# A change to a kernel

A Trainium2 kernel in raw Bass. Each change is traced through the code before it is run; then its result is given, and at the end why.

## The inputs

From the reference program:

~~~python
D_MODEL = 1024
BATCH = 1
SEQ = 128
DEPTH = 2
DEC_BATCH = 1
DEC_SEQ = 1024
PAST_LEN = 128
GRID_W = 64
EPS = 1e-6
N_BRANCH = 3
FN_WIDTH = D_MODEL // 4
FN_GROUPS = 4
POOL_WINDOWS = (2, 4, 8, 16)
POOL_WIDTH = D_MODEL // 4
POOL_GC = POOL_WIDTH // len(POOL_WINDOWS)
N_HEADS = 8
QK_NOPE = D_MODEL // 16
QK_ROPE = D_MODEL // 32
V_DIM = D_MODEL // 16
Q_RANK = D_MODEL // 4
KV_RANK = D_MODEL // 8
ATT_WIDTH = N_HEADS * V_DIM
ROPE_THETA = 10000.0
Q_BLOCK = 128
IN_SIZES = (FN_WIDTH, FN_WIDTH, POOL_WIDTH, POOL_WIDTH, Q_RANK, KV_RANK, QK_ROPE, ATT_WIDTH, N_BRANCH * D_MODEL)
IN_WIDTH = sum(IN_SIZES)
kernel_name = "hybrid_fourier_pool_mla_diffusion_step"
_drawn_inputs = setup_inputs
def setup_inputs(seed: int = 0) -> dict:
    key = jax.random.key(seed)
    ks = jax.random.split(key, 24)
    f32 = jnp.float32
    def nrm(k, shape, s):
        return jax.random.normal(k, shape, f32) * s
    return {
        'x_prompt': nrm(ks[0], (BATCH, SEQ, D_MODEL), 1.0),
        'x_sample': nrm(ks[1], (DEC_BATCH, DEC_SEQ, D_MODEL), 1.0),
        'cache_ckv': nrm(ks[2], (DEC_BATCH, DEPTH, PAST_LEN, KV_RANK), 1.0),
        'cache_krope': nrm(ks[3], (DEC_BATCH, DEPTH, PAST_LEN, QK_ROPE), 1.0),
        'c': nrm(ks[4], (DEC_BATCH, D_MODEL), 1.0),
        'c_ctx': nrm(ks[5], (D_MODEL,), 1.0),
        'norm_g': 1.0 + nrm(ks[6], (DEPTH, D_MODEL), 0.02),
        'w_mod': nrm(ks[7], (DEPTH, D_MODEL, 3 * D_MODEL), 0.5 * D_MODEL ** -0.5),
        'b_mod': nrm(ks[8], (DEPTH, 3 * D_MODEL), 0.01),
        'w_in': nrm(ks[9], (DEPTH, D_MODEL, IN_WIDTH), D_MODEL ** -0.5),
        'pool_w': nrm(ks[10], (DEPTH, len(POOL_WINDOWS), POOL_GC, POOL_GC), POOL_GC ** -0.5),
        'pool_scale': 1.0 + nrm(ks[11], (DEPTH, POOL_WIDTH), 0.02),
        'q_norm_g': 1.0 + nrm(ks[12], (DEPTH, Q_RANK), 0.02),
        'w_q_up': nrm(ks[13], (DEPTH, Q_RANK, N_HEADS * (QK_NOPE + QK_ROPE)), Q_RANK ** -0.5),
        'kv_norm_g': 1.0 + nrm(ks[14], (DEPTH, KV_RANK), 0.02),
        'w_kv_up': nrm(ks[15], (DEPTH, KV_RANK, N_HEADS * (QK_NOPE + V_DIM)), KV_RANK ** -0.5),
        'w_br_a': nrm(ks[16], (DEPTH, FN_WIDTH, D_MODEL), FN_WIDTH ** -0.5),
        'w_br_b': nrm(ks[17], (DEPTH, POOL_WIDTH, D_MODEL), POOL_WIDTH ** -0.5),
        'w_br_c': nrm(ks[18], (DEPTH, ATT_WIDTH, D_MODEL), ATT_WIDTH ** -0.5),
        'w_out': nrm(ks[19], (DEPTH, D_MODEL, D_MODEL), D_MODEL ** -0.5),
        'final_norm_g': 1.0 + nrm(ks[20], (D_MODEL,), 0.02),
    }
def setup_inputs(seed=0):
    import zlib
    import numpy as np
    out = dict(_drawn_inputs(seed))
    spreads = {}
    factors = {'cache_ckv': 8.0,
     'cache_krope': 8.0,
     'norm_g': 2.944,
     'b_mod': 3.979,
     'pool_scale': 8.0,
     'q_norm_g': 8.0,
     'w_q_up': 2.746,
     'kv_norm_g': 2.918,
     'final_norm_g': 2.947}
    for name, (base, spread) in spreads.items():
        noise = np.random.default_rng([zlib.crc32(name.encode()), seed]).standard_normal(out[name].shape)
        drawn = base * np.exp(spread * noise) if base else spread * noise
        out[name] = __import__('jax').numpy.asarray(drawn.astype(out[name].dtype))
    for name, factor in factors.items():
        out[name] = (out[name] * factor).astype(out[name].dtype)
    return out
~~~

## The kernel

This version passes the check below. Parts that the changes do not touch are left out, as marked.

~~~python
import numpy as np
from concourse import mybir
from concourse.alu_op_type import AluOpType as ALU
F32 = mybir.dt.float32
F32R = mybir.dt.float32r
ACT = mybir.ActivationFunctionType
AX = mybir.AxisListType
P = 128
D = 1024
DEPTH = 2
SEQ = 128
LAT = 1024
PAST = 128
TOK = LAT + SEQ
TT = TOK // P
KF = D // P
CH = 384
NCH = TOK // CH
CT = CH // P
HEADS = 8
NOPE, ROPE, VDIM = 64, 32, 64
QR, KVR = 256, 128
KEYS = LAT + PAST + SEQ
KS = KEYS // P
EPS = 1e-6
GRID_W = 64
WINDOWS = (2, 4, 8, 16)
COL_AIN, COL_AZ, COL_BIN, COL_BZ, COL_Q, COL_KV, COL_CZ, COL_G = 0, 256, 512, 768, 1024, 1280, 1440, 1952
LATENT = QR + KVR + 32
TOK_UNITS = tuple((COL_AIN + P * i, P) for i in range(2)) + tuple((COL_Q + P * i, min(P, LATENT - P * i)) for i in range(4))
FEAT_COLS = tuple(COL_BIN + P * i for i in range(2)) + tuple(COL_AZ + P * i for i in range(2)) \
    + tuple(COL_BZ + P * i for i in range(2)) + tuple(COL_CZ + P * i for i in range(4))
PAD = 8
SAMPLE0, PROMPT0, POOLW = PAD, PAD + LAT + 2 * PAD, LAT + SEQ + 4 * PAD
KVW = 224
def make_tables():
    n = np.arange(P)
    def cs(r, length, scale):
        ang = 2 * np.pi * ((n[:, None] * (8 * n[None, :] + r)) % length) / length if length == LAT \
            else 2 * np.pi * ((n[:, None] * n[None, :]) % length) / length
        return np.cos(ang) * scale, np.sin(ang) * scale
# ... lines 42 to 62 left out
    half = ROPE // 2
# ... lines 64 to 69 left out
    sign = np.tile(np.r_[-np.ones(8), np.ones(8)], 2)
# ... lines 71 to 78 left out
        rows = slice(64 * (g % 2), 64 * (g % 2) + 64)
# ... lines 80 to 88 left out
    def add(layer, name, first, banks, count):
        phases.append(((layer, name), first, banks, count))
# ... lines 91 to 122 left out
GATE_ROWS = 17
BRANCH_TILES = ((0, 2), (2, 4), (4, 8))
LATER = [(0, m) for m in range(16, 24)] + [(l, m) for l in range(1, DEPTH) for m in range(24)]
OUT_COLS = ((0, 256), (256, 640), (640, 1024))
OUT_TILES = ((4, 6), (0, 3), (3, 6))
OUT_DEST = (0, 1, 2, 3, 4, 5, 0, 1)
NORM_IN_OUT = {5: (0, 0, 3), 6: (0, 3, 6), 7: (0, 6, 8)}
NORM_IN_ROWS = {1: 1, 4: 2}
def later(u):
    units = 3 * KF - 2
    return range(len(LATER) * min(u, units) // units, len(LATER) * min(u + 1, units) // units)
def later_item(n):
    n0 = later(GATE_ROWS)[0]
    return ("later", n) if n < n0 else ("last", n - n0)
TILES = HEADS * TT
GROUPS = 5
K_CHUNKS = ((0, 512), (512, 1024), (1024, 1280))
def parts(m):
    return 1 if m % TT == 8 else 3
def score_item(m, c):
    h, j = divmod(m, TT)
    return h * (3 * TT - 2) + 3 * j + c
STEPS = TILES + 3
PE_STEP = (("turn", 0), ("score", 0), ("mix", 0), ("turn", 1), ("score", 1), ("mix", 1),
           ("turn", 2), ("score", 2), ("mix", 2))
DVE_STEP = (("beside", 0), ("unmix", 0), ("low", 0), ("sum", 0), ("max", 0), ("low", 1),
            ("max", 1), ("low", 2))
GATE_STEPS = (TILES - TT + 2, TILES - TT + 4)
BESIDE_STEPS = (1, 2, 3, 4, 5, 6)
def mix_slots(s):
    slots = [None, None, None]
    h, j = divmod(s, TT)
    if j in (3, 5, 7) and h < HEADS:
        slots[1], slots[2] = (h, (j - 3) // 2, (0, 1)), (h, (j - 3) // 2, (2, 3, 4))
    if j in (4, 6, 8) and h < HEADS:
        slots = [(h, (j - 4) // 2, (5,)), (h, (j - 4) // 2, (6, 7)), (h, (j - 4) // 2, (8,))]
    if h and j == 0:
        slots[1], slots[2] = (h - 1, 3, (0, 1)), (h - 1, 3, (2, 3, 4))
    if h and j == 1:
        slots = [(h - 1, 3, (5,)), (h - 1, 3, (6, 7)), (h - 1, 3, (8,))]
    if h and j == 2:
        slots[1] = (h - 1, 4, (0,))
    return slots
VALUE_PARTS = ((0, 9), (9, 10))
def new_values(s):
    h, j = divmod(s, TT)
    return (h // 2, j - 1) if h % 2 == 0 and 0 < h < HEADS and j in (1, 2) else None
def turned(m, c):
    if not 0 <= m < TILES:
        return None
    if parts(m) == 3:
        return c
    return 0 if c == 2 else None
def mixed_in(s):
    for slot in mix_slots(s):
        if slot and (slot[2][-1] == 8 or slot[1] == 4):
            return slot[:2]
    return None
def beside(s):
    h, j = divmod(s, TT)
    if j in BESIDE_STEPS and h + 1 < HEADS:
        n = BESIDE_STEPS.index(j)
        return [("qk"[n // 3], h + 1, n % 3)]
    return []
def attention_items():
    order = [(kind, 0, i) for kind in "kq" for i in range(3)]
    for s in range(STEPS):
        if 1 <= s <= TILES:
            order += [("t", s - 1, g) for g in range(parts(s - 1))]
        order += beside(s)
    return {key: n for n, key in enumerate(order)}
def hybrid_step(nc, x_prompt, x_sample, cache_ckv, cache_krope, c, c_ctx, norm_g, w_mod, b_mod, w_in,
# ... lines 195 to 199 left out
        def __init__(self, start, size):
            self.at, self.end = start, start + size
        def put(self, name, shape, dt=F32):
            t = nc.alloc_sbuf_tensor_at(name, [P] + shape, dt, offset=self.at)
            self.at += (4 * int(np.prod(shape)) + 31) // 32 * 32
            assert self.at <= self.end, name
            return t
# ... lines 207 to 212 left out
    def region(name):
        return Region(*starts[name])
# ... lines 215 to 225 left out
    XB = r.put("branch_high_ab", [2, TOK], F32R)
# ... lines 227 to 233 left out
    mixed_out = r.put("mixed_out", [2 * P])
# ... lines 235 to 254 left out
    BR = region("br").put("branch", [KF, TOK])
    BS = region("br").put("branch_split", [KF, TOK], F32R)
# ... lines 257 to 264 left out
    XH = r.put("xn_high", [KF, TOK], F32R)
    XL = r.put("xn_low", [KF, TOK], F32R)
    r = region("xy")
    qhatT = r.put("qhatT", [2, TOK], F32R)
    V = r.put("values", [KS, HEADS * VDIM])
# ... lines 270 to 276 left out
    XR = r.put("spectrum", [2, 2, 6, P])
    H = region("r2").put("rows", [TT, D])
    Y = region("r2").put("merged", [KF, TOK])
# ... lines 280 to 286 left out
    PT = r.put("probsT", [2, 2, 9, 2 * P], F32R)
# ... lines 288 to 290 left out
    U = r.put("dft_u", [8, 256])
# ... lines 292 to 320 left out
    PS = nc.alloc_psum_tensor("ps", [P, 8, 512], F32)
    sems = {}
    def S(name):
        if name not in sems:
            sems[name] = nc.alloc_semaphore(name)
        return sems[name]
    bank_full = [S(f"bank_full{b}") for b in range(8)]
    bank_free = [S(f"bank_free{b}") for b in range(8)]
    raw_in = [S(f"raw_in{s}") for s in range(4)]
    SMALL = 16 * 13
    attn = attention_items()
    def item(l, phase, n):
        first, banks, start = plan[(l, phase)]
        return first + n % banks, start[n % banks] + n // banks
    def pe_takes(pe, l, phase, n):
        b, use = item(l, phase, n)
        if use:
            pe.wait_ge(bank_free[b], use)
        return b
    def filled(eng, l, phase, n):
        b, use = item(l, phase, n)
        eng.wait_ge(bank_full[b], use + 1)
        return b
    def read_out(eng, l, phase, n):
        b, use = item(l, phase, n)
        eng.wait_ge(bank_free[b], use + 1)
    units = []
    unit_at = {}
    def unit(key, srcs, split, release):
        unit_at[key] = len(units)
        units.append((srcs, split, release))
# ... lines 352 to 355 left out
    def split_unit(key, srcs, dest, release):
        nonlocal n_split
        unit(key, srcs, n_split, None)
        split_plan.append((unit_at[key], dest, last_in.get(dest)))
        last_in[dest] = release
        n_split += 1
    def wcols(w, l, c0, width=P):
        return w[l].rearrange("(k p) n -> p k n", p=P)[:, :, c0:c0 + width]
# ... lines 364 to 390 left out
        arrived_at.append(arrivals[n % 4])
    def split_dest(d):
        if d >= 6:
            return wlat[:, :, :, P * (d - 6):min(P * (d - 5), LATENT)]
        return bs[:, 4 + d if d < 2 else d - 2]
    def raw_unit(n):
        if n in in_place:
            return ws_raw[:, in_place[n], 1]
        return raw[:, n % 4, :, 0:units[n][0][0][2].shape[-1]]
    split_no = {u: k for k, (u, _, _) in enumerate(split_plan)}
    split_k = {key: split_no[n] for key, n in unit_at.items() if n in split_no}
    def turned_place(m, gg, part):
        h, j = divmod(m, TT)
        if j == 8:
            return PTp[:, part:part + 1, :]
        return PT[:, (j // 2) % 2, part, 3 * gg:3 * gg + 3, (j % 2) * P:(j % 2) * P + P]
    def pair_values(pair, k0, k1):
        return V[:, k0:k1, pair * P:(pair + 1) * P].rearrange("p k (h v) -> p k h v", h=2)
    def sums_place(m):
        j = m % TT
        return rinvTp[:] if j == 8 else rinvT[:, (j // 2) % 2, (j % 2) * P:(j % 2) * P + P]
    def arrived(eng, n):
        eng.wait_ge(raw_in[n % 4], arrived_at[n])
    def load_units(sp, lo, hi):
        for n in range(lo, hi):
            srcs = units[n][0]
            if n >= 4:
                _, k, release = units[n - 4]
                if k is not None:
                    sp.wait_ge(S("split_low"), k + 1)
                elif len(release) == 1:
                    sp.wait_ge(S("mod_sum"), release[0])
                else:
                    filled(sp, *release)
            for k0, k1, src in srcs:
                sp.dma_start(raw_unit(n)[:, k0:k1, :], src).then_inc(raw_in[n % 4], 16)
    def load_branch(sp, l, u):
        b3, j = divmod(u, KF)
        k0, k1 = BRANCH_TILES[b3]
        sp.dma_start(wbr[:, u % 2, 0:k1 - k0, :], wcols((w_br_a, w_br_b, w_br_c)[b3], l, j * P))\
            .then_inc(S(f"branch_in{u % 2}"), 16)
    def branch_high(k):
        return XB[:, k % 2, :] if k < 4 else BS[:, k - 4, :]
    def rows_arrived(eng, ch, times):
        eng.wait_ge(S(f"rows_in{ch}"), 16 * CT * times)
    def low_done(eng, n):
        eng.wait_ge(S("xn_low_even"), (n + 1) // 2)
        if n // 2:
            eng.wait_ge(S("xn_low_odd"), n // 2)
    Y_PIECES = [(ch, j) for ch in range(NCH) for j in range(KF - 1)] + [(ch, KF - 1) for ch in range(NCH)]
    def y_low_done(eng, l, ch):
        eng.wait_ge(S("y_low"), NCH * KF * l + (18, 22, 24)[ch])
    def cond_parts(c):
        return [(0, 0, CH)] if (c + 1) * CH <= LAT else [(0, 0, LAT - c * CH), (1, LAT - c * CH, CH)]
# ... lines 445 to 456 left out
        def load_rows(t):
            sp.dma_start(H[:, t, :], xs[:, t, :] if t < 8 else x_prompt[0]).then_inc(S(f"rows_in{t // CT}"), 16)
# ... lines 459 to 506 left out
            def back(full, parked, k0, k1, name, ch=None):
                sl = slice(0, TOK) if ch is None else slice(ch * CH, (ch + 1) * CH)
                sp.dma_start(full[:, k0:k1, sl].bitcast(F32), parked[:, k0:k1, sl]).then_inc(S(name), 16)
# ... lines 510 to 553 left out
    def _(act):
        a = nc.scalar
        def split_high(key):
            k = split_k[key]
            n, dest, free_after = split_plan[k]
            arrived(act, n)
            if free_after:
                filled(act, *free_after)
            a.activation(split_dest(dest)[:, 0], raw_unit(n), ACT.Copy).then_inc(S("split_high"), 1)
        def squares(l, ch, out=xhat):
            if l and out is not xhat:
# ... lines 565 to 577 left out
        def roots(l, ch):
            act.wait_ge(S("mean_sq"), l * NCH + ch + 1)
            a.activation(root[:], ssq[:], ACT.Sqrt).then_inc(S("roots"), 1)
        def norm_values(l, ch, f0, f1):
            for f in range(f0, f1):
# ... lines 583 to 589 left out
                for i, (cond, c0, c1) in enumerate(parts):
                    ins = a.activation(vtmp[:, n % 3, c0:c1], PS[:, b, c0:c1], ACT.Identity,
                                       bias=modT[:, l % 2, f, cond:cond + 1], scale=scaleT[:, f, cond:cond + 1])
                    if i == len(parts) - 1:
                        ins.then_inc(bank_free[b], 1)
        read_out(act, 0, "vec", 0)
        for cond in range(2):
# ... lines 597 to 603 left out
        for l in range(DEPTH):
# ... lines 605 to 609 left out
            for p in range(2):
                for t in range(TT):
# ... lines 612 to 619 left out
                    else:
                        s = t if t < 8 else 9
                        a.activation(qlat[:, t, :], PS[:, b, 0:QR], ACT.Copy)
                        ins = a.activation(kvk[:, s, 0:LATENT - QR], PS[:, b, QR:LATENT], ACT.Copy)
                    ins.then_inc(bank_free[b], 1)
                    if p == 0 and t + 1 in NORM_IN_ROWS:
                        norm_values(l, NORM_IN_ROWS[t + 1], 0, KF)
# ... lines 627 to 633 left out
            for u in range(10):
# ... lines 635 to 639 left out
                if u == 9:
                    filled(act, l, "pool", 5)
                    act.wait_ge(S("small_in"), SMALL * (l + 1))
                    a.activation(wkv_high[:], wkv[:], ACT.Copy).then_inc(S("wkv_high"), 1)
                for ch in range(NCH):
                    b = filled(act, l, "feat", 3 * u + ch)
# ... lines 646 to 651 left out
                    else:
# ... lines 653 to 655 left out
                        ins = a.activation(BR[:, i, ch * CH:(ch + 1) * CH], PS[:, b, 0:CH], ACT.Silu)
                    ins.then_inc(bank_free[b], 1)
            for n in range(4):
                b = filled(act, l, "turn", n)
                w = min(CH, KEYS - CH * n)
                a.activation(ckvT[:, CH * n:CH * n + w], PS[:, b, 0:w], ACT.Copy).then_inc(S("latent_high"), 1)
            act.wait_ge(S("parked"), 16 * 6 * (l + 1))
            for n in range(6):
                b = filled(act, l, "turn", 4 + n)
                kt, ch = n // 3, n % 3
                a.activation(qhatT[:, kt, ch * CH:(ch + 1) * CH], PS[:, b, 0:CH], ACT.Copy).then_inc(S("latent_high"), 1)
            for s in range(KS):
                b = filled(act, l, "val", s)
                a.activation(V[:, s, :], PS[:, b, :], ACT.Copy).then_inc(bank_free[b], 1)
            a.activation(wkv_split[:, :, NOPE:P], wkv_high[:, :, 0:NOPE].bitcast(F32), ACT.Copy).then_inc(S("wkv_kept"), 1)
            for n in range(12):
                b = filled(act, l, "seq", n)
                a.activation(XR[:, n % 2, :, n // 2, :], PS[:, b, 0:256].rearrange("p (c m) -> p c m", c=2),
                             ACT.Copy).then_inc(bank_free[b], 1)
            for n in range(4):
                b = filled(act, l, "turn", 10 + n)
                w = min(CH, KEYS - CH * n)
                a.activation(kT[NOPE:, 0, 0, CH * n:CH * n + w], PS[NOPE:, b, 0:w], ACT.Copy).then_inc(S("kr_high"), 1)
            def exps(m, c):
                if c == 0:
                    act.wait_ge(S("negmax"), l * TILES + m + 1)
                    if m >= 2:
                        filled(act, l, "attn", attn[("t", m - 2, parts(m - 2) - 1)])
                n = score_item(m, c)
                b = filled(act, l, "score", n)
                w = CH if parts(m) == 3 else P
                a.activation((P0, P1)[m % 2][:, c * CH:c * CH + w], PS[:, b, 0:w], ACT.Exp,
                             bias=negmax[:, m % 2:m % 2 + 1], accum_out=partsum[:, m % 2, c:c + 1])\
                    .then_inc(bank_free[b], 1)
            def turned_high(m, gg):
                h, j = divmod(m, TT)
# ... lines 692 to 694 left out
                if gg == 0:
                    if j < 8 and h * 4 + j // 2 >= 2:
                        hh, gr = divmod(h * 4 + j // 2 - 2, 4)
                        filled(act, l, "mixed", hh * GROUPS + gr)
                    if j == 8 and h:
                        filled(act, l, "mixed", h * GROUPS - 1)
                n = parts(m)
                ins = a.activation(turned_place(m, gg, 0), PS[:, b, 0:n * P].rearrange("p (k c) -> p k c", k=n), ACT.Copy)
                if gg == n - 1:
                    if j < 8 and j % 2 == 0 and h * 4 + j // 2 >= 2:
                        hh, gr = divmod(h * 4 + j // 2 - 2, 4)
                        act.wait_ge(S("gated"), (l * HEADS + hh) * GROUPS + gr + 1)
                    if j == 8 and h:
                        act.wait_ge(S("gated"), (l * HEADS + h) * GROUPS)
                    ins = a.activation(sums_place(m), PS[:, b, CH:CH + P], ACT.Copy)
                ins.then_inc(S("pt_high"), 1)
            def lift(hh, gr):
                G = hh * GROUPS + gr
                w = 2 * P if gr < 4 else P
                b = filled(act, l, "mixed", G)
                if l * HEADS * GROUPS + G:
                    act.wait_ge(S("gated"), l * HEADS * GROUPS + G)
                rows = slice(VDIM * (hh % 2), VDIM * (hh % 2) + VDIM)
                lows = slice(VDIM * (1 - hh % 2), VDIM * (1 - hh % 2) + VDIM)
                a.activation(mixed_out[rows, 0:w], PS[lows, b, 0:w], ACT.Copy).then_inc(S("lifted"), 1)
            def beside_high(kind, h, i):
                if kind == "q":
                    sl = slice(i * CH, (i + 1) * CH)
                    read_out(act, l, "attn", attn[(kind, h, i)])
                    if h >= 2 and i == 0:
                        filled(act, l, "score", (h - 1) * (3 * TT - 2) - 1)
                    a.activation(qT[:, h % 2, 0, sl], qtmp[:, i % 2, :], ACT.Copy).then_inc(S("q_high"), 1)
                elif kind == "k":
                    b = filled(act, l, "attn", attn[(kind, h, i)])
                    c0, c1 = K_CHUNKS[i]
                    a.activation(kT[0:NOPE, h % 2, 0, c0:c1], PS[0:NOPE, b, 0:c1 - c0], ACT.Copy)\
                        .then_inc(S("k_high"), 1)
            def values_high(pair, part):
                k0, k1 = VALUE_PARTS[part]
                if pair:
                    filled(act, l, "mixed", 2 * pair * GROUPS - 2 + part)
                else:
                    for n in (KS - 2, KS - 1):
                        read_out(act, l, "val", n)
                    filled(act, l, "seq", 11)
                a.activation(vh[:, k0:k1, 0:4:3, :], pair_values(pair, k0, k1), ACT.Copy).then_inc(S("v_high"), 1)
            for i in range(3):
                beside_high("k", 0, i)
# ... lines 743 to 766 left out
            def branch_tile_high(k):
                a.activation(branch_high(k), BR[:, k, :], ACT.Copy).then_inc(S("br_high"), 1)
            def branch_weights_high(u):
                k0, k1 = BRANCH_TILES[u // KF]
                act.wait_ge(S(f"branch_in{u % 2}"), 16 * (l * 3 * KF // 2 + u // 2 + 1))
                a.activation(wbr_high[:, u % 2, 0:k1 - k0, :], wbr[:, u % 2, 0:k1 - k0, :], ACT.Copy)\
                    .then_inc(S("wbr_high"), 1)
# ... lines 774 to 777 left out
            def y_high(ch, j):
                sl = slice(ch * CH, (ch + 1) * CH)
                if ch == 0 and j == 0:
                    act.wait_ge(S("y_sum"), 48 * l + 45)
                if j == KF - 1:
                    act.wait_ge(S("y_sum"), 48 * l + 45 + ch + 1)
                a.activation(XH[:, j, sl], Y[:, j, sl], ACT.Copy).then_inc(S("y_high"), 1)
            for n in range(24):
                if n == KF:
# ... lines 787 to 799 left out
                for ch in range(NCH):
                    b = filled(act, l, "gate", 3 * n + ch)
                    if 3 * n + ch >= 3:
                        read_out(act, l, "branch", 3 * n + ch - 3)
                    a.activation(sig[:, ch, :], PS[:, b, 0:CH], ACT.Sigmoid).then_inc(bank_free[b], 1)
                    if n == 23:
                        if ch == NCH - 1:
# ... lines 807 to 833 left out
    def _(pool):
        g = nc.gpsimd
        def split_low(key):
            k = split_k[key]
            n, dest, _ = split_plan[k]
            pool.wait_ge(S("split_high"), k + 1)
            d = split_dest(dest)
            g.tensor_tensor(d[:, 1], raw_unit(n), d[:, 0].bitcast(F32), ALU.subtract).then_inc(S("split_low"), 1)
        def norm_low(l, ch, f0=0, f1=KF):
            for f in range(f0 + f0 % 2, f1, 2):
                n = l * NCH * KF + ch * KF + f
                pool.wait_ge(S("xn_high"), n + 1)
                sl = slice(ch * CH, (ch + 1) * CH)
                g.tensor_tensor(XL[:, f, sl], vtmp[:, (ch * KF + f) % 3, :], XH[:, f, sl].bitcast(F32),
                                ALU.subtract).then_inc(S("xn_low_even"), 1)
# ... lines 849 to 852 left out
        for l in range(DEPTH):
# ... lines 854 to 887 left out
            def own_done():
                for name, value in done.items():
                    if value:
                        pool.wait_ge(S(name), value)
            def values_low(pair, part):
                own_done()
                done["v_ready"] += 1
                pool.wait_ge(S("v_high"), l * HEADS + 2 * pair + part + 1)
                k0, k1 = VALUE_PARTS[part]
                g.tensor_tensor(vh[:, k0:k1, 1:3, :], pair_values(pair, k0, k1), vh[:, k0:k1, 0:4:3, :].bitcast(F32),
                                ALU.subtract).then_inc(S("v_ready"), 1)
            def q_low(h, i):
                own_done()
                done["q_low"] += 1
                pool.wait_ge(S("q_high"), (l * HEADS + h) * 3 + i + 1)
                sl = slice(i * CH, (i + 1) * CH)
                g.tensor_tensor(qT[:, h % 2, 1, sl], qtmp[:, i % 2, :], qT[:, h % 2, 0, sl].bitcast(F32), ALU.subtract)\
                    .then_inc(S("q_low"), 1)
            def gated(hh, gr):
                own_done()
                done["gated"] += 1
                G = hh * GROUPS + gr
# ... lines 910 to 917 left out
                read_out(pool, l, "mixed", G)
                g.tensor_tensor(x, mixed_out[rows, 0:w], x, ALU.mult).then_inc(S("gated"), 1)
            pool.wait_ge(S("wkv_high"), l + 1)
            g.tensor_tensor(wkv_split[:], wkv[:], wkv_high[:].bitcast(F32), ALU.subtract).then_inc(S("wkv_low"), 1)
# ... lines 922 to 946 left out
            def branch_weights_low(u):
                k0, k1 = BRANCH_TILES[u // KF]
                pool.wait_ge(S("wbr_high"), l * 3 * KF + u + 1)
                g.tensor_tensor(wbr_low[:, u % 2, 0:k1 - k0, :], wbr[:, u % 2, 0:k1 - k0, :],
                                wbr_high[:, u % 2, 0:k1 - k0, :].bitcast(F32), ALU.subtract).then_inc(S("wbr_low"), 1)
            def merged(u, ch):
                q = 3 * (u - KF) + ch
                sl = slice(ch * CH, (ch + 1) * CH)
                read_out(pool, l, "branch", 3 * u + ch)
                if u < 2 * KF:
                    read_out(pool, l, "branch", 3 * (u - KF) + ch)
                else:
                    pool.wait_ge(S("y_sum"), 48 * l + q - 23)
                g.tensor_tensor(Y[:, u % KF, sl], Y[:, u % KF, sl], prod[:, q % 2, :], ALU.add).then_inc(S("y_sum"), 1)
# ... lines 961 to 989 left out
    def _(dve):
        v = nc.vector
        def norm_factors(l, ch):
            gch = l * NCH + ch
            dve.wait_ge(S("squares"), CT * (gch + 1))
            v.tensor_scalar(ssq[:], ssq[:], 1.0 / D, EPS, ALU.mult, ALU.add).then_inc(S("mean_sq"), 1)
            dve.wait_ge(S("roots"), gch + 1)
            v.reciprocal(rinv[:], root[:]).then_inc(S("rinv"), 1)
            dve.wait_ge(S("rinv"), gch + 1)
        def norm_rows(ch):
            for tt in range(CT):
                v.tensor_scalar(xhat[:, tt, :], H[:, ch * CT + tt, :], rinv[:, tt:tt + 1], None, ALU.mult)\
                    .then_inc(S("xhat"), 1)
        def final_rows(ch):
            norm_factors(DEPTH, ch)
            if ch == 0:
                dve.wait_ge(S("final_in"), 16)
            for tt in range(CT):
                t = ch * CT + tt
                v.scalar_tensor_tensor(H[:, t, :], H[:, t, :], rinv[:, tt:tt + 1], finalB[:], ALU.mult,
                                       ALU.mult).then_inc(S("y_rows"), 1)
        def norm_dve(l, ch, f0=0, f1=KF):
            for f in range(f0, f1):
                n = ch * KF + f
                read_out(dve, l, "norm", n)
                if l and f == 0:
                    filled(dve, l - 1, "out", 2 * TT + ch * CT + CT - 1)
                sl = slice(ch * CH, (ch + 1) * CH)
                v.tensor_copy(XH[:, f, sl], vtmp[:, n % 3, :]).then_inc(S("xn_high"), 1)
                if f % 2:
                    dve.wait_ge(S("xn_high"), l * NCH * KF + n + 1)
                    v.tensor_tensor(XL[:, f, sl], vtmp[:, n % 3, :], XH[:, f, sl].bitcast(F32), ALU.subtract)\
                        .then_inc(S("xn_low_odd"), 1)
        def later_modulation(n):
            l, m = LATER[n]
            b = filled(dve, 0, *later_item(n))
            if n:
                dve.wait_ge(S("mod_ready"), n)
            v.tensor_reduce(mod_pair[:], PS[:, b, 0:2 * P].rearrange("p (c m) -> p c m", c=2), AX.X, ALU.add)\
                .then_inc(bank_free[b], 1)
            read_out(dve, 0, *later_item(n))
            v.tensor_tensor(modT[:, l % 2, m, :], mod_pair[:], vecT[:, 24 * l + m:24 * l + m + 1].broadcast_to([P, 2]),
                            ALU.add).then_inc(S("mod_ready"), 1)
# ... lines 1033 to 1045 left out
        def scales(l):
            for cond in range(2):
                ins = v.scalar_tensor_tensor(scaleT[:, :, cond], modT[:, l % 2, 8:16, cond], 1.0,
                                             vecT[:, 48 + 8 * l:56 + 8 * l], ALU.add, ALU.mult)
            ins.then_inc(S("scale_ready"), 1)
        filled(dve, 0, "vec", 0)
        v.tensor_copy(vecT[:], PS[:, 6, 0:84]).then_inc(bank_free[6], 1)
        read_out(dve, 0, "vec", 0)
        for m in range(16):
# ... lines 1055 to 1057 left out
            b = filled(dve, 0, "mod", m)
            v.tensor_copy(mod_flat[0:2, m, :], PS[0:2, b, 0:P]).then_inc(bank_free[b], 1)
        b = filled(dve, 0, "modt", 0)
        v.tensor_tensor(modT[:, 0, 0:16, :], PS[:, b, 0:32].rearrange("p (m c) -> p m c", c=2),
                        vecT[:, 0:16].unsqueeze(2).broadcast_to([P, 16, 2]), ALU.add).then_inc(bank_free[b], 1)
        read_out(dve, 0, "modt", 0)
        scales(0)
        norm_dve(0, 0)
        for l in range(DEPTH):
# ... lines 1067 to 1112 left out
            def head_weights(h):
                u = h % 2
                if h >= 2:
                    filled(dve, l, "attn", attn[("q", h - 2, 2)])
                c0 = h * (NOPE + ROPE)
                v.tensor_copy(wq[:, u, :, 0:96], wq_raw[:, :, c0:c0 + 96])
                for a2 in range(2):
                    for hf in range(2):
                        dst = wq[:, u, :, 96 + 16 * a2 + 8 * hf:104 + 16 * a2 + 8 * hf]
                        so = c0 + NOPE + 16 * a2 + 8 * (1 - hf)
                        ins = v.tensor_scalar(dst, wq_raw[:, :, so:so + 8], 1.0 if hf else -1.0, None, ALU.mult)
                ins.then_inc(S("wq_high"), 1)
            def head_weights_low(h):
                u = h % 2
                dve.wait_ge(S("wq_high"), l * HEADS + h + 1)
                c0 = h * (NOPE + ROPE)
                v.tensor_tensor(wq_low[:, u, :, 0:96], wq_raw[:, :, c0:c0 + 96], wq[:, u, :, 0:96].bitcast(F32), ALU.subtract)
                for a2 in range(2):
                    for hf in range(2):
                        cols = slice(96 + 16 * a2 + 8 * hf, 104 + 16 * a2 + 8 * hf)
                        so = c0 + NOPE + 16 * a2 + 8 * (1 - hf)
                        ins = v.scalar_tensor_tensor(wq_low[:, u, :, cols], wq_raw[:, :, so:so + 8], 1.0 if hf else -1.0,
                                                     wq[:, u, :, cols].bitcast(F32), ALU.mult, ALU.subtract)
                ins.then_inc(S("wq_ready"), 1)
# ... lines 1137 to 1154 left out
            for n in range(6):
# ... lines 1156 to 1160 left out
                v.scalar_tensor_tensor(x, PS[:, b, 0:CH], vecT[:, 64 + 2 * l + kt:65 + 2 * l + kt], x, ALU.mult, ALU.mult)\
                    .then_inc(bank_free[b], 1)
            filled(dve, l, "feat", 29)
            dve.wait_ge(S("parked"), 16 * 6 * (l + 1))
            for n in range(4):
# ... lines 1166 to 1168 left out
                dve.wait_ge(S("latent_high"), 10 * l + n + 1)
                v.tensor_tensor(ckv_low[:, sl], PS[:, b, 0:w], ckvT[:, sl].bitcast(F32), ALU.subtract).then_inc(bank_free[b], 1)
            ss, dd = dft_sd[:, 0:4, :], dft_sd[:, 4:8, :]
            half = 0.5 ** 0.5
# ... lines 1173 to 1183 left out
            v.scalar_tensor_tensor(U[:, 2], atok[:, 2], half, dd[:, 0], ALU.mult, ALU.add)
            v.scalar_tensor_tensor(U[:, 6], atok[:, 2], -half, dd[:, 0], ALU.mult, ALU.add).then_inc(S("dft8"), 1)
            v.scalar_tensor_tensor(U[:, 3], atok[:, 3], -half, dd[:, 2], ALU.mult, ALU.subtract).then_inc(S("dft8"), 1)
            v.scalar_tensor_tensor(U[:, 7], atok[:, 3], -half, dd[:, 2], ALU.mult, ALU.add).then_inc(S("dft8"), 1)
            for n in range(6):
                b = filled(dve, l, "turn", 4 + n)
# ... lines 1190 to 1192 left out
                v.tensor_tensor(qhat_low[:, kt, sl], PS[:, b, 0:CH], qhatT[:, kt, sl].bitcast(F32), ALU.subtract)\
                    .then_inc(bank_free[b], 1)
            head_weights_low(0)
            head_weights_low(1)
            for n in range(4):
# ... lines 1198 to 1201 left out
                v.tensor_tensor(kT[NOPE:, 0, 1, sl], PS[NOPE:, b, 0:w], kT[NOPE:, 0, 0, sl].bitcast(F32), ALU.subtract)\
                    .then_inc(bank_free[b], 1)
            def beside_dve(kind, h, i):
                b = filled(dve, l, "attn", attn[(kind, h, i)])
                if kind == "q":
# ... lines 1207 to 1209 left out
                    sl = slice(i * CH, (i + 1) * CH)
                    v.tensor_tensor(qtmp[:, i % 2, :], PS[:, b, 0:CH], q_scale[:, sl], ALU.mult).then_inc(bank_free[b], 1)
                elif kind == "k":
                    c0, c1 = K_CHUNKS[i]
                    dve.wait_ge(S("k_high"), (l * HEADS + h) * 3 + i + 1)
                    v.tensor_tensor(kT[0:NOPE, h % 2, 1, c0:c1], PS[0:NOPE, b, 0:c1 - c0],
                                    kT[0:NOPE, h % 2, 0, c0:c1].bitcast(F32), ALU.subtract).then_inc(bank_free[b], 1)
            for i in range(3):
                beside_dve("k", 0, i)
            for n in range(6):
# ... lines 1220 to 1229 left out
                else:
                    zp = BR[:, kt, LAT:TOK]
                    ins = v.tensor_tensor(zp, PS[:, b, 0:P], zp, ALU.mult)
                ins.then_inc(bank_free[b], 1)
            for i in range(3):
                beside_dve("q", 0, i)
            def maxes(m, c):
                b = filled(dve, l, "score", score_item(m, c))
                w = CH if parts(m) == 3 else P
                v.tensor_reduce(partmax[:, m % 2, c:c + 1], PS[:, b, 0:w], AX.X, ALU.max).then_inc(S("partmax"), 1)
            def negmaxes(m):
                dve.wait_ge(S("partmax"), l * HEADS * (3 * TT - 2) + score_item(m, parts(m) - 1) + 1)
                if m >= 2:
                    read_out(dve, l, "score", score_item(m - 2, parts(m - 2) - 1))
                v.tensor_reduce(negmax[:, m % 2:m % 2 + 1], partmax[:, m % 2, 0:parts(m)], AX.X, ALU.max, negate=True)\
                    .then_inc(S("negmax"), 1)
            def turned_low(m, gg):
                b = filled(dve, l, "attn", attn[("t", m, gg)])
                dve.wait_ge(S("pt_high"), l * HEADS * (3 * TT - 2) + score_item(m, gg) + 1)
                n = parts(m)
                v.tensor_tensor(turned_place(m, gg, 1), PS[:, b, 0:n * P].rearrange("p (k c) -> p k c", k=n),
                                turned_place(m, gg, 0).bitcast(F32), ALU.subtract).then_inc(bank_free[b], 1)
            def sum_inverses(m):
                read_out(dve, l, "score", score_item(m, parts(m) - 1))
                g = l * TILES + m
                v.tensor_reduce(rowsum[:, m % 2:m % 2 + 1], partsum[:, m % 2, 0:parts(m)], AX.X, ALU.add)\
                    .then_inc(S("rowsum"), 1)
                dve.wait_ge(S("rowsum"), g + 1)
                if m >= 2:
                    filled(dve, l, "attn", attn[("t", m - 2, parts(m - 2) - 1)])
                v.reciprocal(sum_inv[:, m % 2:m % 2 + 1], rowsum[:, m % 2:m % 2 + 1]).then_inc(S("sum_inv"), 1)
            def unmix(hh, gr):
                G = hh * GROUPS + gr
                g = l * HEADS * GROUPS + G
                w = 2 * P if gr < 4 else P
                b = filled(dve, l, "mixed", G)
                dve.wait_ge(S("lifted"), g + 1)
                rows = slice(VDIM * (hh % 2), VDIM * (hh % 2) + VDIM)
                v.tensor_tensor(mixed_out[rows, 0:w], PS[rows, b, 0:w], mixed_out[rows, 0:w], ALU.add)\
                    .then_inc(bank_free[b], 1)
            maxes(0, 0)
            maxes(0, 1)
            for s in range(STEPS):
                if s < TILES:
                    maxes(s, parts(s) - 1)
                    negmaxes(s)
                for what, c in DVE_STEP:
                    if what == "sum" and 1 <= s <= TILES:
                        sum_inverses(s - 1)
                    if what == "unmix" and s and mixed_in(s - 1):
                        unmix(*mixed_in(s - 1))
                    if what == "beside" and s:
                        for it in beside(s - 1):
                            beside_dve(*it)
                    if what == "max" and s + 1 < TILES and c < parts(s + 1) - 1:
                        maxes(s + 1, c)
                    if what == "low" and turned(s - 1, c) is not None:
                        turned_low(s - 1, turned(s - 1, c))
                h, j = divmod(s, TT)
                if j == 7 and h + 2 < HEADS:
# ... lines 1290 to 1292 left out
            def split_low_beside(key):
                k = split_k[key]
                n, dest, _ = split_plan[k]
                dve.wait_ge(S("split_high"), k + 1)
                dve.wait_ge(S("split_low"), k)
                d = split_dest(dest)
                v.tensor_tensor(d[:, 1], raw_unit(n), d[:, 0].bitcast(F32), ALU.subtract).then_inc(S("split_low"), 1)
            def y_low(ch, j):
                sl = slice(ch * CH, (ch + 1) * CH)
                dve.wait_ge(S("y_high"), l * NCH * KF + Y_PIECES.index((ch, j)) + 1)
                v.tensor_tensor(XL[:, j, sl], Y[:, j, sl], XH[:, j, sl].bitcast(F32), ALU.subtract)\
                    .then_inc(S("y_low"), 1)
            def branch_tile_low(k):
                dve.wait_ge(S("br_high"), KF * l + k + 1)
                v.tensor_tensor(BS[:, k, :], BR[:, k, :], branch_high(k).bitcast(F32), ALU.subtract)\
                    .then_inc(S("br_low"), 1)
            def gated_product(u, ch):
                n = u * 3 + ch
                read_out(dve, l, "gate", n)
                b = filled(dve, l, "branch", n)
                if u < KF:
                    dst = Y[:, u, ch * CH:(ch + 1) * CH]
                else:
                    q = n - 3 * KF
                    if q >= 2:
                        dve.wait_ge(S("y_sum"), 48 * l + q - 1)
                    dst = prod[:, q % 2, :]
                v.tensor_tensor(dst, PS[:, b, 0:CH], sig[:, ch, :], ALU.mult).then_inc(bank_free[b], 1)
            for k in range(2):
                branch_tile_low(k)
            for u in range(3 * KF):
# ... lines 1324 to 1330 left out
                if u == GATE_ROWS:
                    for n in range(4):
                        b = filled(dve, l, "gbc", n)
                        v.tensor_copy(gateB[:, n // 2, (n % 2) * 512:(n % 2) * 512 + 512], PS[:, b, :])\
                            .then_inc(bank_free[b], 1)
                if u < 3 * KF - 1:
                    for ch in range(NCH):
# ... lines 1338 to 1354 left out
            for p in range(3):
                o0, o1 = OUT_COLS[p]
                for t in range(TT):
# ... lines 1358 to 1361 left out
                    v.tensor_tensor(tmpw[:, n % 2, 0:o1 - o0], PS[:, b, 0:o1 - o0], gateB[:, int(t == 8), o0:o1],
                                    ALU.mult).then_inc(bank_free[b], 1)
                    if l + 1 < DEPTH and p == 2:
                        if t == 4:
# ... lines 1366 to 1377 left out
    def _(pe):
        mm = nc.tensor.matmul
        def three_pass(out, wh, wl, xh, xl, first, last):
            mm(out, wh, xh, start=first, stop=False)
            mm(out, wh, xl, start=False, stop=False)
            return mm(out, wl, xh, start=False, stop=last)
        def mod_item(m):
            b = pe_takes(pe, 0, "mod", m)
            nu = unit_at[("mod", 0, m)]
            arrived(pe, nu)
            for k in range(KF):
                ins = mm(PS[0:2, b, 0:P], silu_c[:, k, :], raw[:, nu % 4, k, :], start=(k == 0), stop=(k == KF - 1))
            ins.then_inc(bank_full[b], 1)
        def mod_rows(n):
            b = pe_takes(pe, 0, *later_item(n))
            pe.wait_ge(S("mod_sum"), 16 * (n + 1))
            for cond in range(2):
                ins = nc.tensor.transpose(PS[:, b, cond * P:(cond + 1) * P], mod_sums[:, n % 2, cond, :], ident[:])
            ins.then_inc(bank_full[b], 1)
        def norm_turn(l, ch, f0, f1):
            if f0 == 0:
                pe.wait_ge(S("xhat"), 9 * l + CT * (ch + 1))
            for f in range(f0, f1):
                b = pe_takes(pe, l, "norm", ch * KF + f)
                for tt in range(CT):
                    ins = nc.tensor.transpose(PS[:, b, tt * P:(tt + 1) * P], xhat[:, tt, f * P:(f + 1) * P], ident[:])
                ins.then_inc(bank_full[b], 1)
# ... lines 1405 to 1416 left out
        for l in range(DEPTH):
# ... lines 1418 to 1431 left out
            def columns(phase, l, u, ch, n):
                b = pe_takes(pe, l, phase, n)
                sl = slice(ch * CH, (ch + 1) * CH)
                weights = split_dest(split_plan[split_k[(phase, l, u)]][1])
                for k in range(KF):
                    ins = three_pass(PS[:, b, 0:CH], weights[:, 0, k, :], weights[:, 1, k, :], XH[:, k, sl],
                                     XL[:, k, sl], k == 0, k == KF - 1)
                ins.then_inc(bank_full[b], 1)
            def pool_products():
                pe.wait_ge(S("small_in"), SMALL * (l + 1))
                for n in range(6):
                    kt, ch = n // 3, n % 3
                    pe.wait_ge(S("pooled"), 4 * l + 2 * kt + 2)
                    b = pe_takes(pe, l, "pool", n)
                    for cond, c0, c1 in cond_parts(ch):
                        o = SAMPLE0 + ch * CH if cond == 0 else PROMPT0 - c0
                        ins = mm(PS[:, b, c0:c1], pool_mat[:, kt, :], binp[:, kt, o + c0:o + c1], start=True, stop=True)
                    ins.then_inc(bank_full[b], 1)
# ... lines 1450 to 1456 left out
            def turn_keys(first, c0):
                for n in range(4):
                    b = pe_takes(pe, l, "turn", first + n)
                    for s in range(3 * n, min(3 * n + 3, KS)):
                        ins = nc.tensor.transpose(PS[:, b, (s - 3 * n) * P:(s - 3 * n + 1) * P], kvk[:, s, c0:c0 + P], ident[:])
                    ins.then_inc(bank_full[b], 1)
# ... lines 1463 to 1532 left out
            def scores(m, c):
# ... lines 1534 to 1539 left out
                    if h == 1:
                        pe.wait_ge(S("kr_ready"), l + 1)
                u = h % 2
                qs = slice(j * P, (j + 1) * P)
                ks = slice(9 * P, 10 * P) if j == 8 else slice(c * CH, (c + 1) * CH)
                b = pe_takes(pe, l, "score", score_item(m, c))
                three_pass(PS[:, b, 0:P if j == 8 else CH], qT[:, u, 0, qs], qT[:, u, 1, qs], kT[:, u, 0, ks],
                           kT[:, u, 1, ks], True, True).then_inc(bank_full[b], 1)
            def turn(m, gg):
                read_out(pe, l, "score", score_item(m, gg))
                b = pe_takes(pe, l, "attn", attn[("t", m, gg)])
                for q in range(parts(m)):
                    ins = nc.tensor.transpose(PS[:, b, q * P:(q + 1) * P],
                                              (P0, P1)[m % 2][:, (3 * gg + q) * P:(3 * gg + q + 1) * P], ident[:])
                if gg == parts(m) - 1:
                    pe.wait_ge(S("sum_inv"), l * TILES + m + 1)
                    ins = nc.tensor.transpose(PS[:, b, CH:CH + P], sum_inv[:, m % 2:m % 2 + 1].broadcast_to([P, P]), ident[:])
                ins.then_inc(bank_full[b], 1)
            def mix(hh, gr, kts):
                G = hh * GROUPS + gr
                if kts[0] == 0:
                    pe_takes(pe, l, "mixed", G)
                    if gr in (0, 4):
                        pe.wait_ge(S("v_ready"), l * HEADS + 2 * (hh // 2) + (1 if gr == 0 else 2))
                w = 2 * P if gr < 4 else P
                b = item(l, "mixed", G)[0]
                for kt in kts:
                    if kt % 3 == 0:
                        for j in ((2 * gr, 2 * gr + 1) if gr < 4 else (8,)):
                            read_out(pe, l, "attn", attn[("t", hh * TT + j, kt // 3)])
                    if gr < 4:
                        sl, xh, xl = kt, PT[:, gr % 2, 0, kt, :], PT[:, gr % 2, 1, kt, :]
                    else:
                        sl, xh, xl = 9, PTp[:, 0, :], PTp[:, 1, :]
                    last = kt == 8 or gr == 4
                    vhl = vh[:, sl, 2 * (hh % 2):2 * (hh % 2) + 2, :].rearrange("p a v -> p (a v)")
                    mm(PS[:, b, 0:w], vhl, xh, start=(kt == 0 or gr == 4), stop=False)
                    ins = mm(PS[:, b, 0:w], vhl, xl, start=False, stop=last)
                if last:
                    ins.then_inc(bank_full[b], 1)
            for i in range(3):
                beside_pe("q", 0, i)
            for c in range(3):
                scores(0, c)
            def gate_high(ch):
                if ch == 0:
                    pe.wait_ge(S("split_low"), split_k[("gate", l, 0)] + 1)
                    pe.wait_ge(S("xn_high_back"), 16 * (l + 1))
                b = pe_takes(pe, l, "gate", ch)
                for part in range(2):
                    for k in range(KF):
                        mm(PS[:, b, 0:CH], bs[:, 4, part, k, :], XH[:, k, ch * CH:(ch + 1) * CH],
                           start=(part == 0 and k == 0), stop=False)
            def gate_low(ch):
                b = item(l, "gate", ch)[0]
                for k in range(KF):
                    ins = mm(PS[:, b, 0:CH], bs[:, 4, 0, k, :], XL[:, k, ch * CH:(ch + 1) * CH], start=False,
                             stop=(k == KF - 1))
                ins.then_inc(bank_full[b], 1)
# ... lines 1599 to 1612 left out
            def gate_rows(n):
                cond, hf = n // 2, n % 2
                if n == 0:
                    pe.wait_ge(S("mod_ready"), 8 if l == 0 else len(LATER))
                b = pe_takes(pe, l, "gbc", n)
                for q in range(4):
                    f = 16 + 4 * hf + q
                    ins = nc.tensor.transpose(PS[:, b, q * P:(q + 1) * P],
                                              modT[:, l % 2, f, cond:cond + 1].broadcast_to([P, P]), ident[:])
                ins.then_inc(bank_full[b], 1)
# ... lines 1623 to 1664 left out
_INS = ["x_prompt", "x_sample", "cache_ckv", "cache_krope", "c", "c_ctx", "norm_g", "w_mod", "b_mod", "w_in",
        "pool_w", "pool_scale", "q_norm_g", "w_q_up", "kv_norm_g", "w_kv_up", "w_br_a", "w_br_b", "w_br_c",
        "w_out", "final_norm_g"]
_OUTS = [(1, SEQ, D), (1, LAT, D), (1, DEPTH, SEQ, KVR), (1, DEPTH, SEQ, ROPE)]
def kernel(**inputs):
# ... lines 1670 to 1675 left out
    for name in _INS:
        a = _np.ascontiguousarray(inputs[name])
        arrays[f"in_{name}"] = a
        args.append(nc.dram_tensor(f"in_{name}", a.shape, _mybir.dt.from_np(a.dtype), kind="ExternalInput").ap())
    for name, a in make_tables().items():
        a = _np.ascontiguousarray(a, dtype=_np.float32)
        arrays[f"tab_{name}"] = a
        tab[name] = nc.dram_tensor(f"tab_{name}", a.shape, _mybir.dt.float32, kind="ExternalInput").ap()
    outs = [nc.dram_tensor(f"out_{i}", s, _mybir.dt.float32, kind="ExternalOutput").ap() for i, s in enumerate(_OUTS)]
    park = [nc.dram_tensor(n, s, _mybir.dt.float32).ap()
# ... lines 1686 to 1690 left out
~~~

## The check

Each version is built for the chip and then run in the instruction-level simulator with its race detector on. The run must end, and the outputs must be finite and agree with the reference within bounds. A version can fail by a data race, a semaphore race, a deadlock, NaN or inf, wrong values, a read of memory that it has not written, or a refusal by the build. The simulator fills memory that was never written with NaN and refuses most reads of bytes that still belong to an earlier tile.

## Change 1, to the kernel above

~~~diff
--- before.py
+++ after.py
@@ -409,6 +409,9 @@
     def sums_place(m):
         j = m % TT
         return rinvTp[:] if j == 8 else rinvT[:, (j // 2) % 2, (j % 2) * P:(j % 2) * P + P]
+    def mixed_half(l, G, w):
+        o = 2 * P * (G % 2)
+        return item(l, "mixed", G)[0], slice(o, o + w)
     def arrived(eng, n):
         eng.wait_ge(raw_in[n % 4], arrived_at[n])
     def load_units(sp, lo, hi):
@@ -716,7 +719,7 @@
                     act.wait_ge(S("gated"), l * HEADS * GROUPS + G)
                 rows = slice(VDIM * (hh % 2), VDIM * (hh % 2) + VDIM)
                 lows = slice(VDIM * (1 - hh % 2), VDIM * (1 - hh % 2) + VDIM)
-                a.activation(mixed_out[rows, 0:w], PS[lows, b, 0:w], ACT.Copy).then_inc(S("lifted"), 1)
+                a.activation(mixed_out[rows, 0:w], PS[lows, b, mixed_half(l, G, w)[1]], ACT.Copy).then_inc(S("lifted"), 1)
             def beside_high(kind, h, i):
                 if kind == "q":
                     sl = slice(i * CH, (i + 1) * CH)
@@ -1265,7 +1268,7 @@
                 b = filled(dve, l, "mixed", G)
                 dve.wait_ge(S("lifted"), g + 1)
                 rows = slice(VDIM * (hh % 2), VDIM * (hh % 2) + VDIM)
-                v.tensor_tensor(mixed_out[rows, 0:w], PS[rows, b, 0:w], mixed_out[rows, 0:w], ALU.add)\
+                v.tensor_tensor(mixed_out[rows, 0:w], PS[rows, b, mixed_half(l, G, w)[1]], mixed_out[rows, 0:w], ALU.add)\
                     .then_inc(bank_free[b], 1)
             maxes(0, 0)
             maxes(0, 1)
@@ -1558,11 +1561,12 @@
             def mix(hh, gr, kts):
                 G = hh * GROUPS + gr
                 if kts[0] == 0:
-                    pe_takes(pe, l, "mixed", G)
+                    b, use = item(l, "mixed", G)
+                    pe.wait_ge(bank_free[b], use - (1 if G else 0))
                     if gr in (0, 4):
                         pe.wait_ge(S("v_ready"), l * HEADS + 2 * (hh // 2) + (1 if gr == 0 else 2))
                 w = 2 * P if gr < 4 else P
-                b = item(l, "mixed", G)[0]
+                b, half = mixed_half(l, G, w)
                 for kt in kts:
                     if kt % 3 == 0:
                         for j in ((2 * gr, 2 * gr + 1) if gr < 4 else (8,)):
@@ -1573,8 +1577,8 @@
                         sl, xh, xl = 9, PTp[:, 0, :], PTp[:, 1, :]
                     last = kt == 8 or gr == 4
                     vhl = vh[:, sl, 2 * (hh % 2):2 * (hh % 2) + 2, :].rearrange("p a v -> p (a v)")
-                    mm(PS[:, b, 0:w], vhl, xh, start=(kt == 0 or gr == 4), stop=False)
-                    ins = mm(PS[:, b, 0:w], vhl, xl, start=False, stop=last)
+                    mm(PS[:, b, half], vhl, xh, start=(kt == 0 or gr == 4), stop=False)
+                    ins = mm(PS[:, b, half], vhl, xl, start=False, stop=last)
                 if last:
                     ins.then_inc(bank_full[b], 1)
             for i in range(3):
~~~

### Trace

1. The diff, hunk by hunk.
 - Helper `mixed_half(l, G, w)`: returns the mixed bank and columns `256*(G % 2)` up to `256*(G % 2) + w`, with w 256 or 128.
 - `lift` (ScalarE): the PS read moves to that half; `bank_full` wait and `lifted` are unchanged.
 - `unmix` (VectorE): the PS read moves to that half; it still increments `bank_free[b]`.
 - `mix` entry (TensorE): `pe_takes`, a wait for `use`, becomes a wait for `use - 1`, except `use` at G = 0.
 - `mix` bank lookup: takes `b, half`.
 - `mix` matmuls: the output goes to `half`, with unchanged start/stop flags.

2. Shapes and columns. G = 0 gives 0:256, G = 1 gives 256:512, G = 4 (w = 128) gives 0:128, G = 5 gives 256:512, G = 39 gives 256:384. All lie inside the 512 fp32 of one bank. Writer, `lift` and `unmix` use the same G and w, so each reads columns that its own group wrote. `item(l, "mixed", G)[0]` is an integer index and `half` a slice, so the operands stay two-dimensional and legal.

3. Counting. `item` returns `first + n % banks, start[n % banks] + n // banks`. The bank plan is left out. With one bank, use = start + G. G = 0 waits start, G = 1 waits start, G = 2 waits start + 1, G = 39 waits start + 38. `unmix(G)` raises the count to start + G + 1. So G = 2 waits for `unmix(0)`, the last reader of half 0. Within a layer, each half's bytes are protected on reuse. Does that also cover ScalarE's read? `unmix` waits `lifted >= g + 1`, so its increment comes after `lift`. Byte reuse closes under one bank.

4. Accumulation flags. Does the `start` of G + 1 destroy group G? The Trainium skill's PSUM page says the first matmul clears the written bits of the whole 2 KiB bank in the quadrants it writes, but not the data. From `mix_slots`: group 0 gets kts (0,1),(2,3,4) at j = 3 and (5,),(6,7),(8,) at j = 4; group 1 starts at j = 5. Group 3 ends at j = 1 of the next head, group 4 runs at j = 2, and the next group 0 starts at j = 3. No two groups are open together, and TensorE's matmuls complete in program order. The finished sums stay readable, so this suspicion fails.

5. Deadlock. The new wait is weaker than the old one and no increment is removed. No new cycle can arise. `filled` waits on `bank_full` are thresholds met by TensorE's own ordered increments, so an early G + 1 increment cannot stand in for G: the count start + G + 1 already requires group G complete.

6. Bank sharing. The old wait kept TensorE out of the bank until `unmix(G - 1)` had read it. Now TensorE may write columns 256:512 for G = 1 while ScalarE and VectorE read columns 0:256 of the same bank for G = 0. The partitions also meet: `vhl` has 2 * 64 = 128 columns, so the output covers partitions 0 to 127; `lift` reads `PS[lows, ...]` and `unmix` reads `PS[rows, ...]`, each 64 of those partitions. The Trainium skill's PSUM page states that a TensorE write against a ScalarE or VectorE read in one bank and quadrant collides even at disjoint columns. Does some other wait order them?

7. First trip, l = 0, h = 0. `mixed_in(4)` is (0, 0), so VectorE calls `unmix(0, 0)` in its step 5, after `maxes(5, 2)`, `negmaxes(5)` and `beside_dve`, and before `low` 0. Group 1 starts on TensorE in step 5, at `("mix", 1)`, after `turn` 0, `score` 0, an empty `mix` 0, `turn` 1 and `score` 1.

8. Waits of that `mix(0, 1, (0, 1))`.
 - `bank_free[b] >= use - 1` is start, reached before group 0.
 - `v_ready` is awaited only for gr 0 or 4, so not here.
 - `read_out` of ("t", 2, 0) and ("t", 3, 0): `turned_low(3, 0)` runs in VectorE step 4, before `unmix(0, 0)`.
 None of the three orders the pair.

9. Waits earlier in TensorE step 5. `turn(4, g)` for g = 0, 1 waits that the exps of m = 4 are read out; these need `negmax` of m = 4, from VectorE step 4. It also takes an attn bank. The attn order is t(4,0), t(4,1), t(4,2), beside(5), preceded by beside(4). With two attn banks t(4,1) waits for beside(4), which VectorE reads just before `unmix`; more banks point earlier. Only a single attn bank would require t(4,0)'s low part, after `unmix`. That count is in the left-out plan. The score for m = 6 takes a bank whose earlier item is of m = 4 or 5; `exps(5, 0)` needs at most `negmaxes(5)`, also before `unmix`. Part of `scores` is left out; its visible condition concerns `h == 1`.

10. Could ScalarE carry the order back? `turned_high(4, 2)` waits `gated >= 1`, which follows `unmix`. It works on the turn part 2 of m = 4, and TensorE issues that turn only after `("mix", 1)`. So this cannot hold back the first matmul of group 1. The ordering through `gated` arrives one slot too late.

11. Middle trip. Group 2 of any head starts at j = 7, while `unmix` of group 1 is in the VectorE step with j = 7: the same shape and same missing edge. Last trip: group 4 at j = 2 against `unmix` of group 3 in step j = 2, again starting in `mix` 1. Here `v_ready` for gr 4 concerns values already made for the head pair, and does not name the preceding `unmix`. The pattern repeats across heads.

12. If "mixed" had two banks instead, parity would fix one half per bank, and G = 2 would wait start, reached before `unmix(0)`, on the same bytes. That too would be unordered accesses to PSUM, so the finding does not rest on the one-bank reading.

13. Weighing: columns, flags, counts and progress hold for one mixed bank. The removed wait was the visible edge between the readers of group G and the matmuls of group G + 1 in the same bank and quadrants, and the printed lines give no replacement unless attn has a single bank. The forecast is a PSUM bank conflict between TensorE's write and the `lift` or `unmix` read, first possible at G = 1 against G = 0; finite wrong values would be secondary.

Verdict before the run: it fails with a data race (chance of passing: 9 in 100).

### Result

The version failed with a data race.

~~~text
PsumBankConflict: PSUM bank conflict (core 0): PE WRITE(ps) and the earlier DVE READ(ps) both use PSUM bank 5, partitions 0-31, and nothing orders them: the earlier instruction is DVE instruction #277 and engine PE is only synchronized with DVE instructions through #276.
Prior Instruction I-7825 : DVE TensorTensor wait:S[lifted]>=1 out=[dt.float32@mixed_out_60_set:[[256, 64], [1, 256]]] in=[dt.float32@ps_set+2560:[[4096, 64], [1, 256]], dt.float32@mixed_out_60_set:[[256, 64], [1, 256]]] op=AluOpType.add  update:S[bank_free5]++1
Current Instruction I-15793 :  PE Matmult wait:S[bank_free6]>=38 out=[dt.float32@ps_set+2816:[[4096, 128], [1, 256]]] in=[dt.float32r@probsT_105_set+4608:[[9216, 128], [1, 256]], dt.float32r@head_values_110_set:[[2560, 128], [1, 128]]] start_tensor_calc=True stop_tensor_calc=False tile_size=(128, 128) tile_position=(0, 0) 
~~~

## Why change 1 failed

Another version passed the same check. Against the failing version (the hunks that bear on the fault; 2 others are left out):

~~~diff
--- before.py
+++ after.py
@@ -145,7 +145,7 @@
 STEPS = TILES + 3
 PE_STEP = (("turn", 0), ("score", 0), ("mix", 0), ("turn", 1), ("score", 1), ("mix", 1),
            ("turn", 2), ("score", 2), ("mix", 2))
-DVE_STEP = (("beside", 0), ("unmix", 0), ("low", 0), ("sum", 0), ("max", 0), ("low", 1),
+DVE_STEP = (("unmix", 0), ("beside", 0), ("low", 0), ("sum", 0), ("max", 0), ("low", 1),
             ("max", 1), ("low", 2))
 GATE_STEPS = (TILES - TT + 2, TILES - TT + 4)
 BESIDE_STEPS = (1, 2, 3, 4, 5, 6)
@@ -1268,7 +1265,7 @@
                 b = filled(dve, l, "mixed", G)
                 dve.wait_ge(S("lifted"), g + 1)
                 rows = slice(VDIM * (hh % 2), VDIM * (hh % 2) + VDIM)
-                v.tensor_tensor(mixed_out[rows, 0:w], PS[rows, b, mixed_half(l, G, w)[1]], mixed_out[rows, 0:w], ALU.add)\
+                v.tensor_tensor(mixed_out[rows, 0:w], PS[rows, b, 0:w], mixed_out[rows, 0:w], ALU.add)\
                     .then_inc(bank_free[b], 1)
             maxes(0, 0)
             maxes(0, 1)
@@ -1561,12 +1558,11 @@
             def mix(hh, gr, kts):
                 G = hh * GROUPS + gr
                 if kts[0] == 0:
-                    b, use = item(l, "mixed", G)
-                    pe.wait_ge(bank_free[b], use - (1 if G else 0))
+                    pe_takes(pe, l, "mixed", G)
                     if gr in (0, 4):
                         pe.wait_ge(S("v_ready"), l * HEADS + 2 * (hh // 2) + (1 if gr == 0 else 2))
                 w = 2 * P if gr < 4 else P
-                b, half = mixed_half(l, G, w)
+                b = item(l, "mixed", G)[0]
                 for kt in kts:
                     if kt % 3 == 0:
                         for j in ((2 * gr, 2 * gr + 1) if gr < 4 else (8,)):
@@ -1577,8 +1573,8 @@
                         sl, xh, xl = 9, PTp[:, 0, :], PTp[:, 1, :]
                     last = kt == 8 or gr == 4
                     vhl = vh[:, sl, 2 * (hh % 2):2 * (hh % 2) + 2, :].rearrange("p a v -> p (a v)")
-                    mm(PS[:, b, half], vhl, xh, start=(kt == 0 or gr == 4), stop=False)
-                    ins = mm(PS[:, b, half], vhl, xl, start=False, stop=last)
+                    mm(PS[:, b, 0:w], vhl, xh, start=(kt == 0 or gr == 4), stop=False)
+                    ins = mm(PS[:, b, 0:w], vhl, xl, start=False, stop=last)
                 if last:
                     ins.then_inc(bank_full[b], 1)
             for i in range(3):
~~~

The shortened wait in `mix`, `pe.wait_ge(bank_free[b], use - (1 if G else 0))`, causes the race. Group G no longer waits for `unmix` of group G - 1, and the new halves lie in one bank. `ps` offset 2560 is 5 * 512, so it is bank 5, column 0; 2816 is bank 5, column 256. The VectorE read waits `lifted>=1`, so it is `unmix` of group 0. The matmul reads probsT at 4608 = 2 * 9 * 256, which is `gr % 2` = 1, part 0, kt 0: the first matmul of group 1. G = 1 waits only for `start`, which is met before group 0 is read. TensorE is ordered with VectorE only through #276, the instruction before `unmix` (#277), likely the `beside_dve` that precedes it.

`pe_takes(pe, l, "mixed", G)` restores the full wait and cures the fault. The return to `0:w` gives up the halves. Moving `unmix` before `beside` in `DVE_STEP` could order group 1 if attn has two banks, since `turn(4, 1)` would then wait for a `beside_dve` that follows `unmix`. It does not replace the wait in general: group 3 starts at j = 0, where `beside(s - 1)` is empty and no `turn` precedes `("mix", 1)`, and the printed lines show no other edge after `unmix` of group 2. That move alone with the short wait: not run.

A chip would be harmed if the two overlap: the Trainium skill's PSUM page says a TensorE write and a VectorE read in one bank and quadrant collide even at disjoint columns, with error 1004 and mostly wrong data in the reader. The message itself gives the missing order.

The trace in hindsight. The forecast was right. Steps 6 to 9 decided it: same bank and partitions, full wait gone, no other edge before `("mix", 1)`. Step 12 is false: "That too would be unordered accesses to PSUM". With two banks, G = 2 starts at j = 7 and first needs `read_out` of ("t", 4, 0); `turned_low(4, 0)` follows `unmix(0, 0)` in VectorE step 5, so that pair is ordered. Its conclusion "the finding does not rest on the one-bank reading" falls too. Steps 3 and 9 leaned on the left-out bank plan, and the m = 6 score in step 9 on left-out order. The result settles the doubts: groups 0 and 1 share bank 5, so there is one mixed bank, and the sync through #276 confirms that no later VectorE edge covers it.

To carry over. When a change splits a PSUM bank into column halves and relaxes the wait for the bank, check that each write by TensorE is still ordered after the other engines' reads anywhere in that bank and quadrant, not only in its own half.
